# A change to a kernel

A Trainium2 kernel in raw Bass. Each change is traced through the code before it is run; then its result is given, and at the end why.

## The inputs

From the reference program:

~~~python
D_MODEL = 1024
BATCH = 1
SEQ = 256
DEPTH = 1
SSM_EXPAND = 2
SSM_D_INNER = SSM_EXPAND * D_MODEL
SSM_HEAD_DIM = 64
SSM_HEADS = SSM_D_INNER // SSM_HEAD_DIM
SSM_GROUPS = 4
SSM_HPG = SSM_HEADS // SSM_GROUPS
SSM_STATE = 128
SSM_CONV = 4
SSM_CHUNK = 128
SSM_CONV_DIM = SSM_D_INNER + 2 * SSM_GROUPS * SSM_STATE
NSA_HEADS = 16
NSA_HEAD_DIM = 64
NSA_WIDTH = NSA_HEADS * NSA_HEAD_DIM
NSA_KV_GROUPS = 2
NSA_HPG = NSA_HEADS // NSA_KV_GROUPS
NSA_KV_WIDTH = NSA_KV_GROUPS * NSA_HEAD_DIM
CMP_BLOCK = 32
CMP_STRIDE = 16
CMP_HIDDEN = 256
SEL_BLOCK = 64
SEL_TOPK = 4
WINDOW = 512
NSA_QBLOCK = 64
ROPE_THETA = 10000.0
MOE_GROUPS = 4
EXPERTS_PER_GROUP = 8
N_EXPERTS = MOE_GROUPS * EXPERTS_PER_GROUP
EXPERT_TOPK = 2
EXPERT_HIDDEN = 256
NORM_EPS = 1e-6
IN_SIZES = (SSM_D_INNER, SSM_CONV_DIM, SSM_HEADS, NSA_WIDTH, NSA_KV_WIDTH, NSA_KV_WIDTH, NSA_KV_WIDTH, NSA_KV_WIDTH, NSA_KV_WIDTH, NSA_KV_WIDTH, 3 * NSA_HEADS, D_MODEL, D_MODEL)
DEPTH_2 = 2
GRID_W = 64
def setup_inputs(seed=0):
    out = dict(first_inputs(seed))
    for name, value in second_inputs(seed + 1).items():
        if name != "x":
            out[name + "_2"] = value
    return out
def setup_inputs(seed=0):
    import zlib
    import numpy as np
    out = dict(_drawn_inputs(seed))
    spreads = {}
    factors = {'cmp_pe_k': 8.0,
     'cmp_pe_v': 8.0,
     'b_router_group': 5.32,
     'b_router_expert': 4.677,
     'norm1_g_2': 8.0,
     'norm2_g_2': 6.491,
     'ffn_conv_b_2': 7.038,
     'gqa_q_norm_g_2': 8.0,
     'gqa_k_norm_g_2': 8.0,
     'mla_q_norm_g_2': 8.0,
     'mla_kv_norm_g_2': 8.0,
     'final_norm_g_2': 2.785}
    for name, (base, spread) in spreads.items():
        noise = np.random.default_rng([zlib.crc32(name.encode()), seed]).standard_normal(out[name].shape)
        drawn = base * np.exp(spread * noise) if base else spread * noise
        out[name] = jnp.asarray(drawn.astype(out[name].dtype))
    for name, factor in factors.items():
        out[name] = (out[name] * factor).astype(out[name].dtype)
    return out
~~~

## The kernel

This version passes the check below. Parts that the changes do not touch are left out, as marked.

~~~python
import math
from contextlib import ExitStack
import numpy as np
import concourse.bass as bass
from concourse import mybir
F32 = mybir.dt.float32
I32 = mybir.dt.int32
ACT = mybir.ActivationFunctionType
ALU = mybir.AluOpType
AX = mybir.AxisListType
ds = bass.ds
P = 128
# ... lines 13 to 16 left out
T2 = 2 * T
# ... lines 18 to 37 left out
FFN = 2816
FB = FFN // P
# ... lines 40 to 42 left out
SLOTW = 4096
NSLOT = 6
# ... lines 45 to 64 left out
STREAMS = {
    "ada": (4, 4096), "adat": (8, 4096), "z": (4, 4096), "x": (4, 4096), "bc": (4, 2048), "wso": (4, 4096), "gs": (4, 2048),
    "kv": (2, 3072), "cw1": (2, 4096), "q": (4, 2048), "nga": (4, 4096), "wo": (4, 2048),
    "egu": (NE, 4096), "edn": (NE, 2048),
    "ada2": (24, 4096), "gqav": (1, 2048), "gqa": (4, 3072), "gqao": (4, 2048), "up": (2 * FB, 2048), "down": (16, FB * P),
# ... lines 70 to 74 left out
NSA_QUERIES, MOE_PHASE, GQA_QUERIES, MLA_LOW_RANK, MLA_QUERIES, LAST_PHASE = 4, 8, 9, 11, 12, 14
SETUP_DMAS, REST_DMAS, LATE_DMAS = 1 + VT + 2, 3, 5
class Pair:
    def __init__(self, scores=None, values=None, tiles=(), branches=1, w=0, gate=None, output=None):
        self.scores, self.values, self.tiles = scores, values, tiles
        self.branches, self.w, self.gate, self.output = branches, w, gate, output
# ... lines 81 to 137 left out
def build(nc, dr):
    with ExitStack() as ctx:
# ... lines 140 to 147 left out
        resid = sb("resid", [P, KD, T2])
        hn = sb("hn", [P, KD, T2])
# ... lines 150 to 168 left out
        def slot(s, w=SLOTW):
            return ring[:, s * SLOTW:s * SLOTW + w]
# ... lines 171 to 174 left out
        class Place:
            def __init__(self, buf, at=0):
                self.buf, self.at = buf, at
            def __call__(self, *shape):
                n = int(np.prod(shape))
                ap = self.buf[:, self.at:self.at + n]
                self.at += n
                assert self.at <= self.buf.shape[1]
# ... lines 183 to 191 left out
        slot_landed = [sem(f"slot{i}_landed") for i in range(NSLOT)]
        slot_free = [sem(f"slot{i}_free") for i in range(NSLOT)]
        gqa_landed = [sem(f"gqa{i}_landed") for i in range(KVG)]
        gu_landed = [sem(f"gate_up{i}_landed") for i in range(4)]
        dn_landed = [sem(f"down{i}_landed") for i in range(4)]
        phase = sem("phase_ended")
        names = """
# ... lines 199 to 211 left out
            ffn_mm ffn_acc ffn_taps ffn_silu ffn_ev stored""".split()
# ... lines 213 to 224 left out
        after_merged = pl.at
# ... lines 226 to 262 left out
        assert pl.at <= 10752
# ... lines 264 to 271 left out
        assert pl.at <= 4200
# ... lines 273 to 287 left out
        firsts, after, limit, spread = pl(2), pl(1), pl(1), pl(1)
# ... lines 289 to 295 left out
        def w_gate_up(q):
            return (gu_arena, slot(1), slot(0), hn[:, :, :].rearrange("p k t -> p (k t)"))[q]
# ... lines 298 to 300 left out
        assert pl.at <= 2 * SLOTW
        pl = Place(arena)
        o2 = pl(KD, T2)
        o2x = arena[:, 0:KD * T].rearrange("p (k t) -> p k t", k=KD)
        gqa_all = pl(KD, T2)
        gka = pl(KVG, T2)
# ... lines 307 to 313 left out
        ckvn = pl(2, T2)
        mka = [hn, pl(KD, T2)]
# ... lines 316 to 320 left out
        assert pl.at <= 2 * SLOTW
# ... lines 322 to 324 left out
        cq_sq, ckv_sq = Place(spare)(3, T), Place(spare, 3 * T)(2, T2)
        act = Place(arena)(FB, T2)
        ffn_acc = Place(spare)(4, T2)
# ... lines 328 to 332 left out
        nth = {}
        OUT_BANK = (0, 4, 2, 3)
        def since(i, first):
            return not isinstance(i, int) or i >= first
# ... lines 337 to 342 left out
        def _(sp):
            used = [0] * NSLOT
            def stream(trips, plan):
                per = {sl: sum(e[1] == sl for e in plan) for _, sl, _ in plan}
                for x, (name, sl, chunk) in enumerate(plan):
                    nth[name, chunk(0)] = used[sl] + sum(e[1] == sl for e in plan[:x]) + 1
                def body(i):
                    for x, (name, sl, chunk) in enumerate(plan):
                        before = sum(e[1] == sl for e in plan[:x])
                        sp.wait_ge(slot_free[sl], i * per[sl] + (used[sl] + before + 1))
                        sp.dma_start(slot(sl, STREAMS[name][1]), dr[name][bass.ts(chunk(i), P), :]) \
                            .then_inc(slot_landed[sl], 16)
                if trips > 1:
                    with sp.Fori(0, trips) as i:
                        body(i)
                else:
                    body(0)
                for _, sl, _ in plan:
                    used[sl] += trips
            sp.dma_start(consts[:, :], dr["consts"]).then_inc(setup_landed, 16)
            for v in range(VT):
                r = min(P, VR - v * P)
                sp.dma_start(vec_rows[0:r, v, :], dr["vecs"][v * P:v * P + r, :]).then_inc(setup_landed, 16)
            sp.dma_start(pos_i.bitcast(I32), dr["positions"]).then_inc(setup_landed, 16)
            sp.dma_start(resid[:, :, 0:T], dr["xt"].rearrange("p (k t) -> p k t", k=KD)).then_inc(setup_landed, 16)
            def c4(q):
                return lambda i: i * 4 + q
            def c2(q):
                return lambda i: i * 2 + q
            def c1(i):
                return i
            def at(n):
                return lambda i: n + i
            stream(1, [("ada", q, at(q)) for q in range(4)])
            sp.dma_start(rows32[:, 0:2 * HEADS], dr["ssm_rows"]).then_inc(rest_landed, 16)
            sp.dma_start(rows32[:, 3 * HEADS:], dr["route_rows"]).then_inc(rest_landed, 16)
            sp.dma_start(w_small, dr["w_small"].rearrange("p (k n) -> p k n", k=KD)).then_inc(rest_landed, 16)
            stream(1, [("x", 1, at(0)), ("z", 0, at(0)), ("bc", 2, at(0))])
            sp.dma_start(c_row, dr["c_rows"][:, 0:D]).then_inc(late_landed, 16)
            sp.dma_start(c_rows[:, :, :], dr["c_rows"][:, D:3 * D].rearrange("p (v d) -> p v d", v=2)).then_inc(late_landed, 16)
            sp.dma_start(w_route[:, :, :], dr["w_route"].rearrange("p (k n) -> p k n", k=KD)).then_inc(late_landed, 16)
            sp.dma_start(w_cmp2[:, :, :], dr["w_cmp2"].rearrange("p (k n) -> p k n", k=2)).then_inc(late_landed, 16)
            sp.dma_start(resid[:, :, T:T2], dr["ctxt"].rearrange("p (k t) -> p k t", k=KD)).then_inc(late_landed, 16)
            stream(1, [("adat", 3, at(0)), ("x", 1, at(1)), ("bc", 2, at(1)), ("z", 0, at(1))])
            stream(GRP - 2, [("adat", 3, c2(1)), ("x", 1, at(2)), ("bc", 2, at(2)), ("z", 0, at(2)), ("adat", 3, c2(2))])
            stream(1, [("adat", 3, at(5)), ("adat", 1, at(7)), ("gs", 2, at(0)), ("wso", 0, at(0)), ("adat", 3, at(6)),
# ... lines 389 to 399 stand in the diff
                sp.dma_start(w_gate_up(i % 4), dr["egu"][bass.ts(e, P), :]).then_inc(gu_landed[i % 4], 16)
            def load_down(i, e):
                sp.dma_start(w_down(i % 4), dr["edn"][bass.ts(e, P), :]).then_inc(dn_landed[i % 4], 16)
            sp.wait_ge(phase, 3 * (MOE_PHASE - 2))
            load_gate_up(0, 0)
            sp.wait_ge(slot_free[1], used[1] + 1)
            load_gate_up(1, 1)
            sp.wait_ge(slot_free[2], used[2] + 1)
            for i in range(2):
                load_down(i, i)
            sp.wait_ge(slot_free[3], used[3] + 1)
            for i in range(2, 4):
                load_down(i, i)
            sp.wait_ge(slot_free[0], used[0] + 1)
            load_gate_up(2, 2)
            sp.wait_ge(phase, 3 * (MOE_PHASE - 1))
            sp.dma_start(iota, dr["iota"]).then_inc(s["moe_iota"], 16)
# ... lines 417 to 425 left out
                    sp.wait_ge(s["moe_h"], i - 3)
                    load_gate_up(i, expert[i])
                if i >= 6:
                    sp.wait_ge(s["moe_y"], i - 5)
                    load_down(i - 2, expert[i - 2])
            sp.wait_ge(s["moe_y"], ITEMS)
# ... lines 432 to 457 stand in the diff
                    for sl in (1, 2, 3):
# ... lines 459 to 473 stand in the diff
        @block.tensor
        def _(pe):
            used = [0] * NSLOT
            n = counts()
            ended = [0]
            mm, tr = nc.tensor.matmul, nc.tensor.transpose
            for sl in range(4):
                pe.sem_inc(slot_free[sl], 1)
            def end_phase():
                pe.drain().then_inc(phase, 1)
                ended[0] += 1
                pe.wait_ge(phase, 3 * ended[0])
            def landed(sl, i=0):
                pe.wait_ge(slot_landed[sl], (i + used[sl] + 1) * 16)
            def free(*slots):
                for sl in slots:
                    pe.drain().then_inc(slot_free[sl], 1)
            def taken(trips, *slots):
                for sl in slots:
                    used[sl] += trips
# ... lines 494 to 497 left out
            def ada_rows(b, sl, count):
                pe.wait_ge(slot_landed[sl], count * 16)
                for k in range(KD):
                    o = 32 * (k % 4)
                    last = mm(bank[b][o:o + 32, :], csil[:, k, :], slot(sl)[:, k * 512:(k + 1) * 512],
# ... lines 503 to 525 left out
            def gemm(trips, slots, per, kb, rhs, w):
                q4 = len(slots) * per
                with pe.Fori(0, trips) as i:
                    for c, sl in enumerate(slots):
                        landed(sl, i)
                        for b in range(per):
                            m = c * per + b
                            pe.wait_ge(s["gemm_ev"], i * q4 + (n["gemm_mm"] + m + 1))
                            last = dot(bank[m % 4][:, 0:w],
                                       lambda k: slot(sl)[:, (k * per + b) * P:(k * per + b + 1) * P],
                                       lambda k: rhs(k), kb)
                            last.then_inc(s["gemm_mm"], 1)
                        free(sl)
                taken(trips, *slots)
                n["gemm_mm"] += trips * q4
            def gate_dot(m, gsl, gate_at):
                b = m % 2
                return dot(bank[OUT_BANK[m]][:, T:T2],
                           lambda k: slot(gsl)[:, gate_at + (k * 2 + b) * P:gate_at + (k * 2 + b + 1) * P],
                           lambda k: hn[:, k, 0:T], KD)
            def gated_out(pairs, kb, rhs, gate_at, gates_done):
                for i in range(2):
                    for c, (sl, gsl) in enumerate(pairs):
                        landed(sl, i)
                        if gsl != sl:
                            landed(gsl, i)
                        for b in range(2):
                            m = c * 2 + b
                            pe.wait_ge(s["out_ev"], i * 4 + (n["out_mm"] + m + 1))
                            last = dot(bank[OUT_BANK[m]][:, 0:T], lambda k: slot(sl)[:, (k * 2 + b) * P:(k * 2 + b + 1) * P], rhs, kb)
                            if i or m >= gates_done:
                                last = gate_dot(m, gsl, gate_at)
                            last.then_inc(s["out_mm"], 1)
                        free(*sorted({sl, gsl}))
                for sl, gsl in pairs:
                    taken(2, *{sl, gsl})
                n["out_mm"] += 8
# ... lines 563 to 599 left out
            taken(1, 0, 1, 2, 3)
# ... lines 601 to 606 left out
            def project(b, sl, width, first):
                for x in range(2):
                    last = dot(bank[b][:, x * T:(x + 1) * T],
                               lambda k: slot(sl)[:, k * width + (first + x) * P:k * width + (first + x + 1) * P], hx, KD)
# ... lines 611 to 717 left out
            taken(GRP, 0, 1, 2)
            taken(1, 1)
            taken(2 * GRP - 1, 3)
# ... lines 721 to 726 left out
            for sl in (4, 5):
                pe.sem_inc(slot_free[sl], 1)
            gated_out([(0, 2), (3, 5)], DIN // P, lambda k: ynorm[:, k, :], 0, 2)
            taken(2, 1, 4)
            end_phase()
            def kvw(sl, x):
                return lambda k: slot(sl)[:, k * 384 + x * P:k * 384 + (x + 1) * P]
            landed(2)
            dot(bank[0][:, 0:T], kvw(2, 0), hx, KD)
            dot(bank[0][:, T:T2], kvw(2, 1), hx, KD)
            dot(bank[1][:, 0:T], kvw(2, 2), hx, KD)
            landed(3)
            dot(bank[1][:, T:T2], kvw(3, 1), hx, KD)
# ... lines 740 to 756 left out
            for x in range(2):
                landed(1 - x)
                for hb in range(2):
                    o = (x * 2 + hb) * 2 * NCMP
                    last = dot(bank[7][:, o:o + 2 * NCMP],
                               lambda k: slot(1 - x)[:, k * HID + hb * P:k * HID + hb * P + P],
                               lambda k: blk[x][:, k, :], 16)
            last.then_inc(s["hid_mm"], 1)
            free(1, 0)
            taken(1, 0, 1, 2, 3)
            taken(2, 4, 5)
            pe.wait_ge(s["hid_silu"], 1)
            dot(bank[4][:, 256:256 + 2 * NCMP], lambda k: w_cmp2[:, k, 0:P], lambda k: hid[:, k, :], 2)
            for g in range(NKV):
                last = dot(bank[4][0:NCMP, 320 + g * DH:320 + (g + 1) * DH],
                           lambda k: hid[:, 2 + k, g * NCMP:(g + 1) * NCMP], lambda k: w_cmp2[:, k, P:P + DH], 2)
            last.then_inc(s["cmp_mm"], 1)
            pe.wait_ge(s["cmp_ready"], 1)
            end_phase()
            def turn_cmp(j):
                pe.wait_ge(s["cs_ready"], j + 1)
# ... lines 778 to 783 left out
            def queries(j):
# ... lines 785 to 787 left out
                for u in range(2):
                    last = dot(bank[0][:, u * T:(u + 1) * T], lambda k: slot(2)[:, (2 * k + u) * P:(2 * k + u + 1) * P], hx, KD)
# ... lines 790 to 806 left out
            taken(4, 2)
# ... lines 808 to 834 left out
            gated_out([(1, 1), (2, 2)], KD, lambda k: o_t[:, k, :], 2048, 0)
            taken(2, 0, 3)
            end_phase()
            gemm(2, (4, 5), 2, KD, lambda k: merged[:, k, :], T)
# ... lines 839 to 926 left out
            for l in range(2):
                norm(T2)
                if l == 0:
                    landed(0)
                    for t in range(4):
                        last = dot(bank[6 + t // 2][:, (t % 2) * T:(t % 2 + 1) * T], lambda k: hn_block(k)[:, t * P:(t + 1) * P],
                                   lambda k: slot(0)[:, k * T:(k + 1) * T], KD)
                    last.then_inc(s["v_mm"], 1)
                    free(0)
                    taken(1, 0)
# ... lines 937 to 962 left out
                    def gqa_pair(g, b, qt):
                        nk = 4 if qt < 2 else 2
                        k0 = 0 if qt < 2 else T
                        def scores(*out):
                            for e in range(2):
                                rows = slice(64 * e, 64 * e + 64)
                                last = mm(out[e][:, 0:nk * P], gqa_block(b, g)[rows, qt * P:(qt + 1) * P],
                                          gqa_block(2, g)[rows, k0:T2], start=True, stop=True)
                            return last
                        def values(out, pt):
                            for k in range(nk):
                                for e in range(2):
                                    last = mm(out[64 * e:64 * e + 64, qt * P:(qt + 1) * P],
                                              gva[:, k + k0 // P, g * DH:(g + 1) * DH], pt[:, e, k * P:(k + 1) * P],
                                              start=k == 0, stop=k == nk - 1)
                            return last
# ... lines 979 to 985 stand in the diff
                    for b in range(3):
                        last = dot(bank[1 + b][:, 0:T], lambda k: slot(0)[:, k * 384 + b * P:k * 384 + (b + 1) * P],
                                   lambda k: hn_block(k)[:, 0:T], KD)
                    landed(1)
                    for b in range(2):
                        dot(bank[4 + b][:, :], lambda k: slot(1)[:, k * 288 + b * P:k * 288 + (b + 1) * P],
                            lambda k: hn[:, k, :], KD)
                    dot(bank[6][ND:QK, :], lambda k: slot(1)[:, k * 288 + 256:k * 288 + 288], lambda k: hn[:, k, :], KD) \
                        .then_inc(s["kv_mm"], 1)
                    free(0, 1)
                    taken(1, 0, 1)
# ... lines 997 to 1003 left out
                    def heads(it, q, trip):
                        if upto(it, 8):
                            sl = 2 + q
                            landed(sl, trip)
                            uq = slot(sl)[:, 0:576].rearrange("p (k h c) -> p k h c", k=3, h=2)
                            ukv = slot(sl)[:, 576:1088].rearrange("p (k h c) -> p k h c", k=2, h=2)
# ... lines 1010 to 1032 left out
                    taken(4, 2, 3)
# ... lines 1034 to 1051 left out
                    gemm(2, (0, 2), 2, KD, lambda k: o2x[:, k, :], T)
                w = T2 if l == 0 else T
                norm(w)
                with pe.Fori(0, FB // 2) as i:
                    for q in range(2):
                        landed(2 + q, i)
                        pe.wait_ge(s["ffn_ev"], i * 2 + (n["ffn_ev"] + q + 1))
                        for x in range(2):
                            dot(bank[2 * q + x][:, 0:w], lambda k: slot(2 + q)[:, (2 * k + x) * P:(2 * k + x + 1) * P],
# ... lines 1061 to 1073 stand in the diff
        @block.scalar
        def _(act_e):
            n = counts()
            norms = [0]
            ended = [0]
            fn = nc.scalar.activation
            def end_phase():
                act_e.drain().then_inc(phase, 1)
                ended[0] += 1
                act_e.wait_ge(phase, 3 * ended[0])
# ... lines 1084 to 1093 left out
            def shifted(w, shift, layer):
                for k in range(KD):
                    act_e.wait_ge(s["hn_scaled"], n["hn_scaled"] + k + 1)
                    for part in range(w // T):
                        x = hn[:, k, part * T:(part + 1) * T]
                        last = fn(x, x, ACT.Identity, bias=ada[layer][:, shift + k, part:part + 1])
                    last.then_inc(s["hn_ready"], 1)
                n["hn_scaled"] += KD
            def norm(w, shift=None, layer=0, updated=True):
                sums(w, updated)
                if shift is not None:
                    shifted(w, shift, layer)
            def gated_out():
                with act_e.Fori(0, 2) as i:
                    for m in range(4):
                        act_e.wait_ge(s["out_mm"], i * 4 + (n["out_mm"] + m + 1))
                        act_e.wait_ge(s["out_ev"], i * 4 + (n["out_mm"] + m + 1))
                        fn(out_sig[:, m, :], bank[OUT_BANK[m]][:, T:T2], ACT.Sigmoid).then_inc(s["out_sig"], 1)
                n["out_mm"] += 8
# ... lines 1113 to 1173 left out
            def gate(g, b0, b1):
# ... lines 1175 to 1180 left out
            def group(g, last_group):
# ... lines 1182 to 1208 left out
                if not last_group:
                    newest(g + 1, 2)
                    convolved(g + 1)
                    gate(g + 1, 7, 6)
# ... lines 1213 to 1215 left out
            gate(0, 5, 4)
# ... lines 1217 to 1227 left out
            gated_out()
# ... lines 1229 to 1231 left out
            fn(vc_raw, bank[0][:, T:T2], ACT.Copy)
# ... lines 1233 to 1259 left out
            gated_out()
# ... lines 1261 to 1292 left out
            for l in range(2):
                norm(T2, 0, 1 + l, updated=l == 1)
# ... lines 1295 to 1350 left out
                w = T2 if l == 0 else T
                norm(w, 24, 1 + l)
                cw, cb = VO["ffn_conv_w_2"] + l * 3 * 2 * FB, VO["ffn_conv_b_2"] + l * 2 * FB
                with act_e.Fori(0, FB // 2) as i:
                    for q in range(2):
                        j = i * 2 + q
                        act_e.wait_ge(s["ffn_ev"], j + (n["ffn_ev"] + 1))
                        for x in range(2):
                            act_e.wait_ge(s["ffn_mm"], j * 2 + (2 * n["ffn_ev"] + x + 1))
                            fn(ffn_acc[:, 2 * q + x, 0:w], bank[2 * q + x][:, 0:w], ACT.Identity,
                               scale=cols[:, ds(j + (cw + 2 * FB + x * FB), 1)], bias=cols[:, ds(j + (cb + x * FB), 1)]) \
                                .then_inc(s["ffn_acc"], 1)
                        act_e.wait_ge(s["ffn_taps"], j + (n["ffn_ev"] + 1))
                        g = ffn_acc[:, 2 * q + 1, 0:w]
                        fn(g, g, ACT.Silu).then_inc(s["ffn_silu"], 1)
                n["ffn_ev"] += FB
# ... lines 1367 to 1369 left out
        def _(pool):
# ... lines 1371 to 1373 left out
            pool.wait_ge(phase, 3 * (MOE_PHASE - 1))
# ... lines 1375 to 1388 left out
            pool.wait_ge(phase, 3 * MLA_LOW_RANK)
            rows = slice(ND, QK)
            for q in range(2):
                copy(mka[q][rows, :, :], kr_raw[rows].unsqueeze(1).to_broadcast([RD, KD, T2]))
            pool.drain().then_inc(s["cmp_ready"], 1)
        @block.vector
        def _(ve):
# ... lines 1396 to 1401 left out
            ve.sem_inc(s["ffn_ev"], 2)
            def end_phase():
                ve.drain().then_inc(phase, 1)
                ended[0] += 1
                ve.wait_ge(phase, 3 * ended[0])
# ... lines 1407 to 1409 left out
            def ada_bias(layer, src, chunks, first, ncol, bias):
                src = src.rearrange("p (n c) -> p n c", c=2)[:, :, 0:ncol]
                V.tensor_tensor(ada[layer][:, ds(first * 4, chunks * 4), 0:ncol], src,
                                cols[:, ds(first * 4 + bias, chunks * 4)].unsqueeze(2).to_broadcast([P, chunks * 4, ncol]),
                                ALU.add).then_inc(s["ada_ready"], 1)
            sums = [ada_sum[:, 8 * x:8 * x + 8].rearrange("p (n c) -> p n c", c=2) for x in range(2)]
            def ada_turned(sl, landings, layer, first, x, blocks, frees, spare_banks=None):
                if landings is not None:
                    ve.wait_ge(slot_landed[sl], landings)
                ncol = 1 if layer == 0 else 2
                for b in blocks:
                    w = slot(sl)[:, b * D:(b + 1) * D]
                    for v in range(ncol):
                        if v < ncol - 1:
                            products = banks[:, spare_banks:spare_banks + 2, :].rearrange("p b n -> p (b n)")
                        else:
                            products = w
                        V.scalar_tensor_tensor(products, w, 1.0,
                                               c_row if layer == 0 else c_rows[:, v, :], ALU.mult, ALU.mult,
                                               accum_out=sums[x][:, b, v:v + 1])
                    if ncol > 1 and b < blocks[-1]:
                        ve.drain()
                ve.drain().then_inc(slot_free[sl], 1) if frees else ve.drain()
                m, lo = len(blocks), blocks[0]
                bias = VO["b_ada"] if layer == 0 else VO["ada_b_2"] + 48 * (layer - 1)
                V.tensor_tensor(ada[layer][:, ds(first + lo, m), 0:ncol], sums[x][:, lo:lo + m, 0:ncol],
                                cols[:, ds(first + (lo + bias), m)].unsqueeze(2).to_broadcast([P, m, ncol]), ALU.add)
            def modulate(layer, which, ncol, gain):
                for part in range(ncol):
                    V.scalar_tensor_tensor(mod[layer][:, which, part, :], ada[layer][:, 8 + 24 * which:16 + 24 * which, part], 1.0,
                                           cols[:, gain:gain + KD], ALU.add, ALU.mult)
                ve.drain()
            def norm(w, gain, out, shifted):
                ve.wait_ge(s["std_ready"], norms[0] + 1)
                V.reciprocal(rstd[:, 0:w], rstd[:, 0:w])
                ve.drain()
                for k in range(KD):
                    for part in range(w // T):
                        a, b = part * T, (part + 1) * T
                        last = V.scalar_tensor_tensor(out[:, k, a:b], resid[:, k, a:b], gain(part)[:, k:k + 1],
# ... lines 1450 to 1460 stand in the diff
                        if first:
                            V.tensor_tensor(dst, bank[OUT_BANK[m]][:, 0:T], out_sig[:, m, :], ALU.mult).then_inc(s["out_ev"], 1)
                        else:
                            V.tensor_tensor(out_tmp[:, m % 2, :], bank[OUT_BANK[m]][:, 0:T], out_sig[:, m, :], ALU.mult)
# ... lines 1465 to 1473 stand in the diff
                            dst = resid[:, ds(i * per_trip + m, 1), a:b].rearrange("p a t -> p (a t)")
                            last = V.scalar_tensor_tensor(
                                dst, bank[m % 4][:, a:b],
                                ada[layer][:, ds(i * per_trip + (gate + m), 1), part:part + 1].rearrange("p a t -> p (a t)"),
                                dst, ALU.mult, ALU.add)
                        last.then_inc(s["gemm_ev"], 1)
                n["gemm_mm"] += trips * per_trip
            def attention(pairs, per, done, output):
                N = len(pairs)
                for p in range(N + 4):
# ... lines 1484 to 1490 left out
                    if 1 <= p < N + 1:
# ... lines 1492 to 1497 left out
                        if u.gate is not None:
                            V.tensor_tensor(fac, fac, u.gate, ALU.mult)
# ... lines 1500 to 1601 left out
            def group(g, last_group):
# ... lines 1603 to 1618 left out
                if last_group:
                    ada_turned(1, 16 * nth["adat", 2 * GRP - 1], 0, 44, 1, range(4), True)
# ... lines 1621 to 1630 left out
                ada_turned(3, g * 32 + 16 * nth["adat", 0], 0, g * 8 + 16, 0, range(4), True)
# ... lines 1632 to 1651 left out
                if not last_group:
                    ada_turned(3, g * 32 + 16 * nth["adat", 0] + 16, 0, g * 8 + 20, 1, range(4), True)
            for x in range(3):
                taps(0, x)
            group(0, False)
            with ve.Fori(1, GRP - 1) as g:
                group(g, False)
# ... lines 1659 to 1668 stand in the diff
            def over(table, m):
                return table.unsqueeze(1).to_broadcast([P, m, T])
            V.tensor_tensor(k_roped, k_raw, over(ncos[:, :], 3), ALU.mult)
            ve.wait_ge(s["kv_rot"], 1)
            V.tensor_tensor(k_tmp[:, 0:2, :], bank[3][:, :].rearrange("p (a t) -> p a t", a=2), over(nsin[:, :], 2), ALU.mult)
            V.tensor_tensor(k_tmp[:, 2, :], bank[4][:, 0:T], nsin[:, :], ALU.mult)
            ve.drain()
            V.tensor_tensor(k_roped, k_roped, k_tmp, ALU.add).then_inc(s["kv_roped"], 1)
            ve.wait_ge(s["kv_dup"], 1)
            for x, name in enumerate(("cmp_pe_k", "cmp_pe_v")):
                pe_cols = cols[:, VO[name]:VO[name] + 16]
                for g in range(NKV):
                    src = bank[5 + x][:, g * T:(g + 1) * T].rearrange("p (c j) -> p j c", j=STRIDE)
                    for h in range(2):
                        rows = slice(64 * h, 64 * h + 64)
                        for late in range(2):
                            V.tensor_tensor(blk[x][rows, 8 * late:8 * late + 8, g * NCMP:(g + 1) * NCMP],
# ... lines 1686 to 1693 stand in the diff
            ve.drain().then_inc(s["cmp_ready"], 1)
            end_phase()
            gv_ = gates.rearrange("p q (u j h b) -> p u j h q b", u=2, j=4, h=2, b=3)
            for j in range(4):
                for b in range(3):
                    for u in range(2):
                        V.tensor_copy(gsel[:, j, 8 * b + 4 * u:8 * b + 4 * u + 4].rearrange("p (h q) -> p h q", h=2),
# ... lines 1701 to 1734 left out
            queries(0)
            with ve.Fori(1, 4) as j:
                queries(j)
            end_phase()
            def nsa_pair(j, u, qt):
                gate = gsel[:, j, 8:24].rearrange("p (b n) -> p n b", b=2)[:, 4 * u + qt:4 * u + qt + 3:2, :]
                return Pair(branches=2, w=P * (qt + 1), gate=gate)
# ... lines 1742 to 1748 stand in the diff
            norm(T, lambda part: mod[0][:, 1, part, :], hn, True)
            end_phase()
            ve.wait_ge(s["route_pe"], 1)
            def b2(x, m):
                return x.to_broadcast([P, 2, m])
            def first_max(x, rev, top, key, out, m):
                V.tensor_reduce(top, x, AX.X, ALU.max)
# ... lines 1756 to 1880 left out
            for i in range(ITEMS + 2):
# ... lines 1882 to 1893 left out
                if i >= 2:
# ... lines 1895 to 1903 left out
                    V.tensor_tensor(s_t[v % 2], s_ab[:, 0:T], s_ab[:, T:T2], ALU.add).then_inc(s["moe_S"], 1)
# ... lines 1905 to 1910 left out
            for l in range(2):
# ... lines 1912 to 1914 left out
                norm(T2, lambda part: mod[1 + l][:, 0, part, :], hn, True)
                if l == 0:
# ... lines 1917 to 1935 left out
                            ve.drain().then_inc(s["q_roped"], 1)
                    for g in range(KVG):
                        for b in range(3):
                            block_step(b, g)
                    for b in range(2):
                        block_step(b, KVG)
                    end_phase()
# ... lines 1943 to 1950 stand in the diff
                    ve.wait_ge(s["kv_roped"], 2)
                    V.reciprocal(rstd[:, 0:T], rstd[:, 0:T])
                    V.reciprocal(ckv_rstd[:, :], ckv_rstd[:, :])
                    ve.drain()
                    for b in range(3):
                        V.scalar_tensor_tensor(cqn[:, b, :], bank[1 + b][:, 0:T], col("mla_q_norm_g_2", b), rstd[:, 0:T],
# ... lines 1957 to 1964 left out
                    V.tensor_tensor(kr_roped[r, T:T2], bank[6][r, 0:T], consts[r, CO["msin"][0]:CO["msin"][0] + T], ALU.mult)
                    ve.drain()
                    V.tensor_tensor(kr_raw[r, 0:T], kr_roped[r, 0:T], kr_roped[r, T:T2], ALU.add)
# ... lines 1968 to 1989 left out
                    gemm(2, 4, T, 16, 2)
                w = T2 if l == 0 else T
                norm(w, lambda part: mod[1 + l][:, 1, part, :], hn, True)
                cw = VO["ffn_conv_w_2"] + l * 3 * 2 * FB
                with ve.Fori(0, FB // 2) as i:
                    for q in range(2):
                        j = i * 2 + q
                        for tap in (0, 2):
                            for x in range(2):
                                if tap == 0:
                                    ve.wait_ge(s["ffn_acc"], j * 2 + (2 * n["ffn_ev"] + x + 1))
                                u = bank[2 * q + x][:, 0:w].rearrange("p (a t) -> p a t", t=T)
                                a = ffn_acc[:, 2 * q + x, 0:w].rearrange("p (a t) -> p a t", t=T)
                                uu, aa = (u[:, :, 0:T - 1], a[:, :, 1:T]) if tap == 0 else (u[:, :, 1:T], a[:, :, 0:T - 1])
                                V.scalar_tensor_tensor(aa, uu, cols[:, ds(j + (cw + tap * 2 * FB + x * FB), 1)], aa,
                                                       ALU.mult, ALU.add)
                            ve.drain() if tap == 0 else ve.drain().then_inc(s["ffn_taps"], 1)
# ... lines 2007 to 2016 stand in the diff
    import concourse.bacc as bacc
    from concourse.bass_utils import run_bass_kernel_spmd as run
    x = {k: np.asarray(v) for k, v in inputs.items()}
    def rows(a):
        return np.broadcast_to(a, (P,) + a.shape)
    w_in, up, down, ada2 = x["w_in"][0], x["ffn_w_up_2"], x["ffn_w_down_2"], x["ada_w_2"]
# ... lines 2023 to 2036 left out
    chunks = {
# ... lines 2038 to 2044 left out
        "kv": [pack(w_in, span(O_KC, i, 384)) for i in range(2)],
        "cw1": [pack(x["cmp_w1_k"][0]), pack(x["cmp_w1_v"][0])],
        "q": [pack(w_in, span(O_Q, j, P), span(O_Q, 4 + j, P)) for j in range(4)],
        "nga": [np.concatenate([pack(x["w_nsa_out"][0], c), pack(w_in, span(O_GA, i, 256))], axis=1)
# ... lines 2049 to 2052 left out
        "ada2": [turned(ada2[i // 12], i % 12) for i in range(24)],
        "gqav": [pack(g_in, (1280, 1536))],
        "gqa": [pack(g_in, span(0, g, 256), span(1024, g, 64), span(1024, g, 64)) for g in range(4)],
        "gqao": [pack(x["gqa_w_out_2"][0], c) for c in n256],
        "up": [pack(up[i // FB], span(0, i % FB, P), span(FFN, i % FB, P)) for i in range(2 * FB)],
        "down": [pack(down[i // 8], span(0, i % 8, P)) for i in range(16)],
# ... lines 2059 to 2078 left out
    sent, dr = {}, {}
    for name, a in arrays.items():
        sent[f"in_{name}"] = np.ascontiguousarray(a)
        dr[name] = nc.dram_tensor(f"in_{name}", a.shape, mybir.dt.from_np(a.dtype), kind="ExternalInput").ap()
    dr["out"] = nc.dram_tensor("out", (P, KD * T), F32, kind="ExternalOutput").ap()
    build(nc, dr)
    got = run(nc, [sent], core_ids=[0]).results[0]["out"]
    return np.ascontiguousarray(got.reshape(P, KD, T).transpose(2, 1, 0).reshape(1, T, D))
~~~

## The check

Each version is built for the chip and then run in the instruction-level simulator with its race detector on. The run must end, and the outputs must be finite and agree with the reference within bounds. A version can fail by a data race, a semaphore race, a deadlock, NaN or inf, wrong values, a read of memory that it has not written, or a refusal by the build. The simulator fills memory that was never written with NaN and refuses most reads of bytes that still belong to an earlier tile.

## Change 1, to the kernel above

~~~diff
--- before.py
+++ after.py
@@ -389,11 +389,10 @@
                        ("wso", 3, at(1))])
             stream(1, [("gs", 5, at(1)), ("ada2", 1, at(0)), ("ada2", 4, at(1)), ("gs", 2, at(2)), ("wso", 0, at(2)),
                        ("ada2", 1, at(2)), ("gs", 5, at(3)), ("wso", 3, at(3)), ("ada2", 4, at(3))])
-            stream(1, [("cw1", 1, at(0)), ("kv", 2, at(0)), ("kv", 3, at(1)), ("ada2", 4, at(4)), ("ada2", 5, at(5)),
-                       ("cw1", 0, at(1)), ("ada2", 4, at(6)), ("ada2", 5, at(7))])
+            stream(1, [("cw1", 1, at(0)), ("kv", 2, at(0)), ("kv", 3, at(1)), ("cw1", 0, at(1))])
             stream(4, [("q", 2, c1)])
-            stream(1, [("nga", 1, at(0)), ("ada2", 0, at(8)), ("ada2", 3, at(9)), ("nga", 2, at(1)), ("nga", 1, at(2)),
-                       ("ada2", 0, at(10)), ("nga", 2, at(3)), ("ada2", 3, at(11))])
+            stream(1, [("nga", 1, at(0)), ("ada2", 0, at(4)), ("ada2", 3, at(5)), ("nga", 2, at(1)), ("nga", 1, at(2)),
+                       ("ada2", 0, at(8)), ("nga", 2, at(3)), ("ada2", 3, at(9))])
             sp.wait_ge(phase, 3 * (NSA_QUERIES + 1))
             stream(2, [("wo", 4, c2(0)), ("wo", 5, c2(1))])
             def load_gate_up(i, e):
@@ -432,26 +431,15 @@
             def up_stream(l):
                 def load(j, q):
                     sp.dma_start(slot(2 + q, STREAMS["up"][1]), dr["up"][bass.ts(j, P), :]).then_inc(slot_landed[2 + q], 16)
-                def load_ada(i, sl):
-                    sp.dma_start(slot(sl), dr["ada2"][bass.ts(i, P), :]).then_inc(slot_landed[sl], 16)
                 for q in range(2):
                     sp.wait_ge(slot_free[2 + q], used[2 + q] + 1)
                     load(FB * l + q, q)
-                if l == 0:
-                    nth["ada2", 12] = used[0] + 1
-                    sp.wait_ge(slot_free[0], used[0] + 1)
-                    load_ada(12, 0)
                 with sp.Fori(1, FB // 2) as i:
                     for q in range(2):
                         sp.wait_ge(s["ffn_mm"], i * 4 + (2 * FB * l + 2 * q - 2))
                         load(i * 2 + (FB * l + q), q)
-                    if l == 0:
-                        sp.wait_ge(slot_free[0], i + (used[0] + 1))
-                        load_ada(i + 12, 0)
                 for q in range(2):
                     used[2 + q] += 1
-                if l == 0:
-                    used[0] += FB // 2
             for l in range(2):
                 if l == 0:
                     stream(1, [("gqav", 0, c1)])
@@ -459,15 +447,30 @@
                         sp.wait_ge(slot_free[sl], used[sl] + 1)
                     for g in range(KVG):
                         sp.dma_start(w_gqa(g), dr["gqa"][bass.ts(g, P), :]).then_inc(gqa_landed[g], 16)
-                    stream(1, [("ada2", 0, at(23))])
                     sp.wait_ge(s["q_mm"], 4 + 3 * KVG)
-                    stream(2, [("gqao", 1, c2(0)), ("gqao", 2, c2(1))])
+                    stream(1, [("gqao", 1, at(0)), ("gqao", 2, at(1))])
+                    sp.wait_ge(phase, 3 * (GQA_QUERIES + 1))
+                    stream(1, [("ada2", 5, at(6)), ("ada2", 4, at(7)), ("gqao", 1, at(2)), ("ada2", 5, at(10)),
+                               ("gqao", 2, at(3)), ("ada2", 4, at(11))])
                 else:
                     stream(1, [("mla", 0, at(0)), ("mla", 1, at(1))])
                     stream(4, [("mlah", 2, c2(0)), ("mlah", 3, c2(1))])
                     stream(2, [("mlao", 0, c2(0)), ("mlao", 2, c2(1))])
+                if l == 0:
+                    sp.wait_ge(slot_free[2], used[2] + 1)
+                    sp.wait_ge(slot_free[3], used[3] + 1)
+                    stream(1, [("ada2", 5, at(12))])
                 up_stream(l)
-                stream(2, [("down", q, (lambda q: lambda i: i * 4 + (q + 3) % 4 + 8 * l)(q)) for q in (1, 2, 3, 0)])
+                if l == 0:
+                    stream(1, [("down", q, at(q)) for q in range(2)])
+                    sp.wait_ge(s["ffn_ev"], FB + 2)
+                    stream(1, [("ada2", 4, at(13)), ("down", 2, at(2)), ("ada2", 5, at(14)), ("down", 3, at(3)),
+                               ("ada2", 4, at(15)), ("ada2", 5, at(16)), ("down", 0, at(4)), ("ada2", 4, at(17)),
+                               ("down", 1, at(5)), ("ada2", 5, at(18)), ("ada2", 4, at(19)), ("down", 2, at(6)),
+                               ("ada2", 5, at(20)), ("down", 3, at(7)), ("ada2", 4, at(21)), ("ada2", 5, at(22)),
+                               ("ada2", 4, at(23))])
+                else:
+                    stream(2, [("down", q, (lambda q: lambda i: i * 4 + q + 8)(q)) for q in range(4)])
             sp.wait_ge(phase, 3 * LAST_PHASE)
             sp.dma_start(dr["out"].rearrange("p (k t) -> p k t", k=KD), resid[:, :, 0:T]).then_inc(s["stored"], 16)
             sp.wait_ge(s["stored"], 16)
@@ -979,7 +982,6 @@
                         return Pair(scores, values, tiles=[k * P for k in range(nk)])
                     attention([gqa_pair(g, b, t) for g in range(KVG) for b in range(2) for t in range(4)], 4, 16, 8)
                     end_phase()
-                    taken(1, 0)
                     gemm(2, (1, 2), 2, KD, lambda k: o2[:, k, :], T2)
                 else:
                     landed(0)
@@ -1061,13 +1063,11 @@
                                 lambda k: hn_block(k)[:, 0:w], KD).then_inc(s["ffn_mm"], 1)
                 free(2, 3)
                 taken(FB // 2, 2, 3)
-                if l == 0:
-                    taken(FB // 2, 0)
                 n["ffn_ev"] += FB
                 def act_block(k):
                     pe.wait_ge(s["ffn_ev"], n["ffn_ev"] + 2 - FB + max(k + 1, FB - 1))
                     return act[:, k, 0:w]
-                gemm(2, (1, 2, 3, 0), 1, FB, act_block, w)
+                gemm(2, (0, 1, 2, 3), 1, FB, act_block, w)
             norm(T)
             normed()
             end_phase()
@@ -1450,11 +1450,11 @@
                                                       rstd[:, a:b], ALU.mult, ALU.mult)
                     last.then_inc(s["hn_scaled"] if shifted else s["hn_ready"], 1)
                 norms[0] += 1
-            def gated_out(first, ada_slots, taken, chunk):
+            def gated_out(first, ada_slots, taken, chunk, stride):
                 with ve.Fori(0, 2) as i:
                     for m in range(4):
                         sl = ada_slots[m // 2]
-                        ada_turned(sl, i * 16 + 16 * taken[m // 2] if m % 2 == 0 else None, 1, i * 8 + (chunk + m // 2) * 4,
+                        ada_turned(sl, i * 16 + 16 * taken[m // 2] if m % 2 == 0 else None, 1, i * stride + (chunk + m // 2) * 4,
                                    m // 2, range(2) if m % 2 == 0 else range(2, 4), m % 2 == 1, 6)
                         ve.wait_ge(s["out_sig"], i * 4 + (n["out_mm"] + m + 1))
                         dst = merged[:, ds(i * 4 + m, 1), :].rearrange("p a t -> p (a t)")
@@ -1465,9 +1465,27 @@
                             ve.drain()
                             V.tensor_tensor(dst, dst, out_tmp[:, m % 2, :], ALU.add).then_inc(s["out_ev"], 1)
                 n["out_mm"] += 8
-            def gemm(trips, per_trip, w, gate, layer=0):
+            def out_ada(i, m):
+                x, late = m // 2, m % 2
+                ada_turned(5 - x, None if late else i * 16 + 16 * nth["ada2", 6 + x], 1, i * 16 + (24 + 4 * x), x,
+                           range(2 * late, 2 * late + 2), late == 1, 4)
+            def down_ada(i, m):
+                def sums_of(x, blocks, frees):
+                    sl = 5 - x % 2
+                    ada_turned(sl, i * 48 + 16 * (nth["ada2", 12 + x % 2] + x // 2) if blocks[0] == 0 else None, 2,
+                               i * 24 + 4 * x, x % 2, blocks, frees, 4)
+                x = 3 * (m // 2)
+                if m % 2 == 0:
+                    sums_of(x, range(4), True)
+                    sums_of(x + 1, range(2), False)
+                else:
+                    sums_of(x + 1, range(2, 4), True)
+                    sums_of(x + 2, range(4), True)
+            def gemm(trips, per_trip, w, gate, layer=0, beside=None):
                 with ve.Fori(0, trips) as i:
                     for m in range(per_trip):
+                        if beside is not None:
+                            beside(i, m)
                         ve.wait_ge(s["gemm_mm"], i * per_trip + (n["gemm_mm"] + m + 1))
                         for part in range(w // T):
                             a, b = part * T, (part + 1) * T
@@ -1659,10 +1677,8 @@
             group(GRP - 1, True)
             normed(GRP - 1)
             end_phase()
-            gated_out(True, (1, 4), (nth["ada2", 0], nth["ada2", 1]), 0)
-            end_phase()
-            for x in range(2):
-                ada_turned(4 + x, 16 * nth["ada2", 4 + x], 1, 16 + 4 * x, x, range(4), True, 6)
+            gated_out(True, (1, 4), (nth["ada2", 0], nth["ada2", 1]), 0, 8)
+            end_phase()
             ve.wait_ge(s["kv_mm"], 1)
             V.tensor_copy(v_tok.rearrange("p b t d -> p (b t d)"), bank[2][:, :])
             ve.wait_ge(s["kv_raw"], 1)
@@ -1686,8 +1702,6 @@
                                             src[rows, h:STRIDE:2, late:late + NCMP],
                                             pe_cols[rows, 8 * late:8 * late + 8].unsqueeze(2).to_broadcast([64, 8, NCMP]), ALU.add)
             ve.drain().then_inc(s["kv_ready"], 1)
-            for x in range(2):
-                ada_turned(4 + x, 16 * nth["ada2", 6 + x], 1, 24 + 4 * x, x, range(4), True, 5)
             ve.wait_ge(s["cmp_mm"], 1)
             V.tensor_copy(k_cmp, bank[4][:, 256:256 + 2 * NCMP])
             V.tensor_copy(v_cmp[0:NCMP].rearrange("p g d -> p (g d)"), bank[4][0:NCMP, 320:320 + 2 * DH])
@@ -1742,7 +1756,7 @@
             attention([nsa_pair(j, u, qt) for j in range(4) for u in range(2) for qt in range(2)], 2, 0,
                       lambda g, b: V.tensor_copy(o_t[:, g // 2 + 4 * (g % 2), :], b[:, 0:T]))
             end_phase()
-            gated_out(False, (0, 3), (nth["ada2", 8], nth["ada2", 9]), 8)
+            gated_out(False, (0, 3), (nth["ada2", 4], nth["ada2", 5]), 4, 16)
             end_phase()
             gemm(2, 4, T, 16)
             modulate(0, 1, 1, VO["norm2_g"])
@@ -1943,8 +1957,7 @@
                     attention([Pair(branches=1, w=512 if t % 4 < 2 else 256) for t in range(32)], 4, 16,
                               lambda g, b: V.tensor_copy(o2[:, g, :], b))
                     end_phase()
-                    ada_turned(0, 16 * nth["ada2", 23], 2, 44, 0, range(4), True, 6)
-                    gemm(2, 4, T2, 16, 1)
+                    gemm(2, 4, T2, 16, 1, out_ada)
                 else:
                     V.tensor_scalar(qcos[0:QK], C("mcos", QK), QK ** -0.5, None, ALU.mult)
                     V.tensor_scalar(qsin[0:QK], C("msin", QK), QK ** -0.5, None, ALU.mult)
@@ -2007,10 +2020,8 @@
                         ve.wait_ge(s["ffn_silu"], j + (n["ffn_ev"] + 1))
                         V.tensor_tensor(act[:, ds(j, 1), 0:w].rearrange("p a t -> p (a t)"), ffn_acc[:, 2 * q, 0:w],
                                         ffn_acc[:, 2 * q + 1, 0:w], ALU.mult).then_inc(s["ffn_ev"], 1)
-                        if l == 0:
-                            ada_turned(0, i * 16 + 16 * nth["ada2", 12] if q == 0 else None, 2, i * 4, q, range(2 * q, 2 * q + 2), q == 1, 6)
                 n["ffn_ev"] += FB
-                gemm(2, 4, w, 40, 1 + l)
+                gemm(2, 4, w, 40, 1 + l, down_ada if l == 0 else None)
             norm(T, lambda part: cols[:, VO["final_norm_g_2"]:VO["final_norm_g_2"] + KD], resid, False)
             end_phase()
 def kernel(**inputs):
~~~

### Trace

1. Hunks in order.
- SP, main streams: ada2 4..7 leave slots 4 and 5 beside `cw1`/`kv`. Slots 0 and 3 beside `nga` now carry ada2 4, 5, 8, 9.
- SP, `up_stream`: `load_ada` on slot 0 is removed, with its waits and the `used[0] += FB // 2`.
- SP, layer loop: ada2 23 on slot 0 is removed. `gqao` is split, with ada2 6, 7, 10, 11 in slots 5/4. ada2 12 goes to slot 5 before `up_stream`, and ada2 13..23 alternate between slots 4 and 5 beside `down`.
- PE, l == 0: `taken(1, 0)` after attention is removed.
- PE, FFN: `taken(FB // 2, 0)` is removed, and the down gemm's slot order becomes (0, 1, 2, 3).
- DVE: `gated_out` gets `stride`; `out_ada`, `down_ada` and `beside` are added, with products in banks 4 and 5.
- DVE: the `ada_turned` calls in the kv phase (slots 4/5, banks 6-7 and 5-6) are removed.
- DVE: the second `gated_out`, the GQA output gemm, the FFN and the down gemm get new arguments, or lose an `ada_turned`.

2. Chunk arithmetic of the second `gated_out`. The call has chunk 4 and stride 16, so `first` is 16, 20 on trip 0 and 32, 36 on trip 1. Those are ada2 4, 5, 8, 9. SP sends slot 0: 4 then 8, and slot 3: 5 then 9. `i * 16 + 16 * taken[m // 2]` steps one landing per trip. This fits.

3. The first `gated_out`: stride 8, chunk 0 gives 0, 4, 8, 12 for ada2 0..3. Slot 1 holds 0 then 2 and slot 4 holds 1 then 3. This is unchanged in effect.

4. Does anything read ada[1] columns before they are made? `out_ada` writes 24, 28 on trip 0 and 40, 44 on trip 1, so 24..31 and 40..47 arrive during the GQA gemm. The printed gemm reads gate 16..23 there, which step 2 filled. `modulate` of which 0 reads 8..15 and of which 1 reads 32..39. The FFN shift 24.. and gate 40.. are read after that gemm. The position of the layer's `modulate` calls is in lines left out, but 8..15 and 32..39 are both complete before the layer loop.

5. Landing counts in `down_ada`. x = 0, 2 (trip 0) use slot 5 with `nth["ada2", 12] + x // 2`, that is 12 then 14. x = 1 uses slot 4 with ada2 13. For m = 2, 3, x = 3 uses slot 4 (15), x = 4 slot 5 (16) and x = 5 slot 4 (17). On trip 1 each slot has moved by 3, matching `i * 48`; x = 0 is ada2 18 in slot 5. The stream puts 12, 14, 16, 18, 20, 22 in slot 5 and 13, 15, .. 23 in slot 4. This agrees.

6. Down chunks on slots 0..3: l = 0 sends down q and then q + 4; l = 1 sends `i * 4 + q + 8`. PE's slot order (0, 1, 2, 3) consumes the same. SP uses slot 0 only for `gqav` before that in l = 0, and PE's removed `taken(1, 0)` and `taken(FB // 2, 0)` match the two removals on SP. Slot 0 balances.

7. Products in banks 4 and 5 against the gemm: `bank[m % 4]` is 0..3, so TensorE's writes use other banks. PE's next `norm` work starts behind the gemm's results; its exact bank is in left-out lines.

8. Slots 4 and 5 need the same balance between SP and PE, because two loads each were removed from the kv phase. Which lines count them on PE? The unchanged kernel prints, after the `cw1` products:
`taken(1, 0, 1, 2, 3)`
`taken(2, 4, 5)`
The second line stood for ada2 4, 6 in slot 4 and 5, 7 in slot 5. No hunk touches it. The hunk at 459 ends at a line shift of +3 and the next hunk starts at 979/982, also +3, so nothing between them changed.

9. Counting slot 4 on SP: ada2 1 and ada2 3 give `used[4]` = 2. The old kv-phase stream added 2, giving 4; the new one adds 0. Slot 5: gs 1 and gs 3 give 2, and again 2 instead of 4. Earlier printed streams use only slots 0..3.

10. Counting on PE: `gated_out([(0, 2), (3, 5)], ...)` does `taken(2, ...)` for slot 5, and `taken(2, 1, 4)` covers slot 4, so both are 2. The surviving `taken(2, 4, 5)` makes both 4. The old kernel agreed with SP's 4; the new one does not.

11. First use after that: `gemm(2, (4, 5), 2, KD, lambda k: merged[:, k, :], T)`. `landed(4, 0)` waits `slot_landed[4] >= (0 + 4 + 1) * 16` = 80. SP's landings on slot 4 are ada2 1 (16), ada2 3 (32) and the first `wo` (48).

12. Could SP go further and reach 80? The second `wo` in slot 4 waits `slot_free[4] >= 1 * 1 + (2 + 0 + 1)` = 4. The frees are 1 from `pe.sem_inc` and 2 from DVE's `ada_turned` for ada2 1 and 3, total 3. The fourth is PE's `free(4)`, which comes after `landed(4, 0)`. SP therefore stands at that wait. Even if it passed, the landing would be 64, under 80, and the next slot 4 load is behind MoE phases that PE must end.

13. Are other engines able to release it? DVE's gemm waits `gemm_mm`, which PE has not incremented. DVE frees no slot 4 between the first `gated_out` and `out_ada`. ScalarE and GpSimd wait on results or a phase end that need this gemm. The cycle is closed: PE on `slot_landed[4]`, SP on `slot_free[4]`, DVE on `gemm_mm`.

14. Does anything fail before that point? The removed kv-phase calls wrote only ada[1] columns, sums and the PSUM products, which nothing in between reads. The `end_phase` around the first `gated_out` stays once, so phase counts keep. The new slot 0/3 loads reuse the old places and counts: PE's `taken(2, 0, 3)` still fits.

15. Weighing: the column, landing and bank arithmetic of the moved loads closes. The stale `taken(2, 4, 5)` makes PE ask for 80 where at most 48 arrives, on every schedule, in the `wo` gemm. The forecast is a hang there.

Verdict before the run: it deadlocks (chance of passing: 3 in 100).

### Result

The version deadlocked.

~~~text
DeadlockException: Deadlock detected!
simulate(): machine quiescent with 18 timeline(s) still parked — deadlock:
  core 0 I-12325: parked on SemWait { wait: SyncWait { sync_type: semaphore, id: 113, ant_name: Some("slot4_free"), wait_mode: sem_ge_reg, wait_value: None, wait_reg: Some("SP_tmp_222") }, receive_overhead_ns: 0 }
  core 0 I-12371: parked on SemWait { wait: SyncWait { sync_type: semaphore, id: 107, ant_name: Some("slot4_landed"), wait_mode: sem_ge_reg, wait_value: None, wait_reg: Some("PE_tmp_2439") }, receive_overhead_ns: 12 }
  core 0 I-12569: parked on SemWait { wait: SyncWait { sync_type: semaphore, id: 176, ant_name: Some("gemm_mm"), wait_mode: sem_ge_reg, wait_value: None, wait_reg: Some("DVE_tmp_9976") }, receive_overhead_ns: 11 }
  core 0 I-6877: parked on SemWait { wait: SyncWait { sync_type: semaphore, id: 177, ant_name: Some("gemm_ev"), wait_mode: sem_ge_imm, wait_value: Some(5), wait_reg: None }, receive_overhead_ns: 8 }
[cut]
~~~

## Trying a fix

Steps 8 to 12 found this fault. The parked `slot4_landed` wait is PE's request for 80 and the parked `slot4_free` wait is SP's for the second `wo`; both follow from the stale `taken(2, 4, 5)`. The repair must drop that count, which covers slot 5 as well.

~~~diff
--- before.py
+++ after.py
@@ -768,5 +768,4 @@
             free(1, 0)
             taken(1, 0, 1, 2, 3)
-            taken(2, 4, 5)
             pe.wait_ge(s["hid_silu"], 1)
             dot(bank[4][:, 256:256 + 2 * NCMP], lambda k: w_cmp2[:, k, 0:P], lambda k: hid[:, k, :], 2)
~~~

PE then enters the `wo` gemm with a count of 2 for slots 4 and 5, so `landed` asks for 48 and 64, which the two `wo` loads give. Their frees bring each slot to 5, which ada2 6 and 7 need. The risk lies behind this point: buffers that share slots 4 and 5, and what banks 4 and 5 hold, rest on left-out lines. The printed counts of the later streams close. Chance of passing: 86 in 100.

The patched version passed the check.

The pass confirms that with `taken(2, 4, 5)` gone, the counts on slots 4 and 5 fit: those of PE and SP for `wo`, and those of SP and DVE for the later ada2 loads. It cures the fault and gives up no part of the change. It shows no race on the buffers sharing those slots, which the try left to left-out lines, on the paths that ran; the patched version was not run on a chip.

## Why change 1 failed

The rule is in the code: `used` is kept separately on SP and PE, and at each `landed` PE must have counted exactly the loads that SP puts into that slot with `slot_landed` before the one it waits for, those that DVE consumes included. Before the change `taken(2, 4, 5)` was right, because the `cw1`/`kv` stream still sent ada2 4 to 7. On a chip the wait could not be met either: the Trainium skill's guide to debugging hangs lists unsatisfiable semaphore waits as a cause of hangs.

The trace in hindsight. The trace's forecast was right, and steps 8 to 12 decided it; their counts hold.

Step 14 is false in "wrote only ada[1] columns, sums and the PSUM products": the last `v` takes `products = w`, so each call also wrote its slot, and with `frees` true it incremented `slot_free`. The verdict does not depend on it.

Step 13's statement on what ScalarE and GpSimd wait for rests partly on left-out lines; the message has a further wait, `gemm_ev` at 5, whose engine it does not name. The patched version's pass bears out, for the simulator, the arithmetic of steps 2 to 7.

To carry over. When loads are moved off a ring slot whose use is counted separately by the issuing and the consuming engine, find every count on both sides that stood for them, such as `taken`, and recompute the slot's next landed and free waits.
